# A change to a kernel

A Trainium2 kernel in raw Bass. Each change is traced through the code before it is run; then its result is given, and at the end why.

## The inputs

From the reference program:

~~~python
D_MODEL = 1024
BATCH = 1
SEQ = 512
DEPTH = 2
DEC_BATCH = 1
DEC_SEQ = 64
PAST_LEN = 256
CHUNK = 64
Q_BLOCK = 128
ROPE_THETA = 10000.0
NORM_EPS = 1e-6
NEG_INF = -1e30
A_HEADS = 8
A_D_NOPE = 64
A_D_ROPE = 32
A_D_QK = A_D_NOPE + A_D_ROPE
A_D_V = 64
A_D_CQ = 256
A_D_C = 128
A_COLS = A_D_CQ + A_D_C + A_D_ROPE
B_HEADS = 8
B_HD = 64
B_WIDTH = B_HEADS * B_HD
B_W_LORA = 64
B_A_LORA = 64
B_G_LORA = 128
B_PROJ = 3 * B_WIDTH + B_W_LORA + B_A_LORA + B_G_LORA
B_LN_EPS = 64e-5
C_HEADS = 8
C_KV_HEADS = 2
C_HD = 64
C_IDX_HEADS = 8
C_IDX_D = 64
C_TOPK = 256
C_COLS = C_HEADS * C_HD + 2 * C_KV_HEADS * C_HD + C_IDX_HEADS * C_IDX_D + C_IDX_D + C_IDX_HEADS
D_GROUPS = 4
D_WIDTH = 512
D_SPAN = 128
D_COLS = 2 * D_WIDTH
PEER_HEADS = 8
PEER_N_KEYS = 128
PEER_N_EXPERTS = PEER_N_KEYS * PEER_N_KEYS
PEER_DK = 128
PEER_TOPK = 16
PEER_BLOCK = 128
L0_IN = A_COLS + B_PROJ
L1_IN = C_COLS + D_COLS
L0_OUT_IN = A_HEADS * A_D_V + B_WIDTH
L1_OUT_IN = C_HEADS * C_HD + D_WIDTH
~~~

The reference program's inputs, by name, type and shape:

~~~text
x_prompt: float32 [1, 512, 1024]
x_sample: float32 [1, 64, 1024]
cache_a_ckv: float32 [1, 256, 128]
cache_a_krope: float32 [1, 256, 32]
state_b_wkv: float32 [1, 8, 64, 64]
state_b_shift: float32 [1, 1792]
cache_c_k: float32 [1, 256, 2, 64]
cache_c_v: float32 [1, 256, 2, 64]
cache_c_kidx: float32 [1, 256, 64]
l0_norm_mix: float32 [1024]
l0_w_in: float32 [1024, 2208]
a_q_norm: float32 [256]
a_w_uq: float32 [256, 768]
a_kv_norm: float32 [128]
a_w_ukv: float32 [128, 1024]
a_q_gain: float32 [96]
a_k_gain: float32 [96]
b_mu: float32 [1792]
b_w0: float32 [512]
b_w2: float32 [64, 512]
b_a0: float32 [512]
b_a2: float32 [64, 512]
b_g2: float32 [128, 512]
b_kk: float32 [512]
b_ka: float32 [512]
b_rk: float32 [8, 64]
b_ln_g: float32 [512]
b_ln_b: float32 [512]
l0_w_out: float32 [1024, 1024]
l0_norm_ffn: float32 [1024]
l0_peer_wq: float32 [1024, 1024]
l0_peer_keys: float32 [8, 2, 128, 64]
l0_peer_u: float32 [16384, 1024]
l0_peer_v: float32 [16384, 1024]
l1_norm_mix: float32 [1024]
l1_w_in: float32 [1024, 2376]
c_q_gain: float32 [64]
c_k_gain: float32 [64]
c_kidx_gain: float32 [64]
d_ln_g: float32 [512]
d_ln_b: float32 [512]
d_ws: float32 [4, 128, 128]
d_bs: float32 [4, 128]
l1_w_out: float32 [1024, 1024]
l1_norm_ffn: float32 [1024]
l1_peer_wq: float32 [1024, 1024]
l1_peer_keys: float32 [8, 2, 128, 64]
l1_peer_u: float32 [16384, 1024]
l1_peer_v: float32 [16384, 1024]
~~~

## The kernel

This version passes the check below. Parts that the changes do not touch are left out, as marked.

~~~python
from contextlib import ExitStack
import numpy as np
import concourse.bass as bass
from concourse import mybir
P = 128
F32 = mybir.dt.float32
U32 = mybir.dt.uint32
ALU = mybir.AluOpType
ACT = mybir.ActivationFunctionType
AX = mybir.AxisListType
D = 1024
KD = D // P
SEQ, DEC, PAST = 512, 64, 256
NT = 5
TOK = SEQ + DEC
# ... lines 16 to 27 left out
CHK = 64
NCH = TOK // CHK
# ... lines 30 to 32 left out
NK = 128
PH, PK = 8, 16
# ... lines 35 to 39 left out
class Signal:
    def __init__(self, handle):
        self.h, self.base = handle, 0
    def at(self, n):
        return self.base + n
    def end(self, n):
        self.base += n
class Chain:
    def __init__(self, eng, signal, base=0):
        self.eng, self.s, self.base, self.n = eng, signal, base, 0
# ... lines 50 to 56 left out
class Roots:
    half = None
    def __init__(self, sig):
        self.asked, self.done, self.n = sig("roots_asked"), sig("roots_done"), 0
# ... lines 61 to 76 left out
class Room:
    def __init__(self, flat):
        self.flat, self.at = flat, 0
    def take(self, *shape):
        n = int(np.prod(shape))
        v = self.flat[:, self.at:self.at + n]
        self.at += n
        assert self.at <= self.flat.shape[1]
        if len(shape) == 1:
            return v
        names = "abcd"[:len(shape)]
        return v.rearrange(f"p ({' '.join(names)}) -> p {' '.join(names)}", **dict(zip(names[1:], shape[1:])))
OWN = 3 * (CCOLS + 2 * DW) + 4096 + D + 83
SIDE = OWN - 2 * NT * 512
def encoder(nc, io):
    ctx = ExitStack()
    with ctx:
        def sb(stack, name, shape, dt=F32):
            return stack.enter_context(nc.sbuf_tensor(name, shape, dt))
# ... lines 96 to 101 left out
        bank = [pairs[i // 2][:, 512 * (i % 2):512 * (i % 2) + 512] for i in range(8)]
        X = sb(ctx, "X", [P, NT, D])
# ... lines 104 to 109 left out
        side = own[:, 0:SIDE]
        done = Room(own[:, SIDE:])
        OC, OBT = done.take(NT, 512), done.take(4, PADT)
# ... lines 113 to 121 left out
        def norm(stack, tag, gain, src_load, XN, XT, more_loads=None, place=None):
            with ExitStack() as st:
# ... lines 124 to 126 left out
                xz, sq, xn, tr, ev = (sig(n) for n in ("x_zeroed", "squares", "normed", "transposed", "evacuated"))
# ... lines 128 to 308 left out
        with ExitStack() as st:
            XT = sb(st, "XT", [P, KD, PADT])
            by, big = Room(side), Room(wide)
            W = [(by if i == 3 else big).take(KD, n) for i, n in enumerate((ACOLS, 640, 640, BPROJ - 1280))]
# ... lines 313 to 317 left out
            norm(st, "a", io["l0_norm_mix"], True, X, XT, load_w, place=by.take)
# ... lines 319 to 378 left out
        mla(nc, io, sb, sig, bank, ident, wide, side, PA, OC, attention)
        rwkv(nc, io, sb, sig, bank, pairs, CST, IDN, wide, side, PA, PB, OBT, X)
# ... lines 381 to 383 left out
def mla(nc, io, sb, sig, bank, ident, wide, side, PA, OC, attention):
    st = ExitStack()
    big, by = Room(wide), Room(side)
    QT, KT = big.take(AH, PADT), big.take(AH, KT7 * P)
    V, MSK = by.take(KT7, AH, AV), by.take(NT, 512)
    loaded, stored, dve_chain = sig("loaded"), sig("stored"), sig("dve_chain")
    with ExitStack() as s2:
        gq, gc, gains = by.take(ACQ), by.take(AC), by.take(2, AQK)
        wuq, wukv, CQT = big.take(2, AH * AQK), big.take(AH * (ANOPE + AV)), big.take(2, PADT)
# ... lines 393 to 403 left out
        sq, cn, tr, ev = sig("squares"), sig("normed"), sig("transposed"), sig("evacuated")
# ... lines 405 to 411 left out
        with nc.Block() as block:
            @block.sync
            def _(sp):
                for dst, src in (
# ... lines 416 to 419 left out
                ):
                    sp.dma_start(dst, src).then_inc(gl.h, 16)
                for dst, src in (
# ... lines 423 to 427 left out
                ):
                    sp.dma_start(dst, src).then_inc(loaded.h, 16)
# ... lines 430 to 439 left out
            def _(act):
# ... lines 441 to 453 left out
                def take(u):
                    kind, t, kt = units[u]
                    act.wait_ge(up.h, up.at(u + 1))
                    if u >= 3:
                        act.wait_ge(t2.h, t2.at(u - 2))
                    for b in range(2):
                        src = bank[2 * (u % 2) + b]
                        y = Y[:, u % 3, 4 * b:4 * b + 4, :]
                        if kind == "q":
                            ins = act.activation(y, src[:, 0:384].rearrange("p (h n) -> p h n", h=4), ACT.Copy)
                        else:
                            s4 = src[:, :].rearrange("p (h n) -> p h n", h=4)
                            act.activation(y[:, :, 0:ANOPE], s4[:, :, 0:ANOPE], ACT.Copy)
                            ins = act.activation(V[:, t, 4 * b:4 * b + 4, :], s4[:, :, ANOPE:], ACT.Copy)
                    ins.then_inc(cp.h, 1)
                def give(u):
                    kind, t, kt = units[u]
                    act.wait_ge(t2.h, t2.at(u + 1))
                    dst = QT if kind == "q" else KT
                    for b in range(2):
                        act.activation(dst[0:AQK, 4 * b:4 * b + 4, t * P:(t + 1) * P],
# ... lines 475 to 477 left out
                take(0)
                take(1)
                for u in range(NU):
                    if u + 2 < NU:
                        take(u + 2)
                    give(u)
            @block.vector
            def _(dve):
# ... lines 486 to 495 left out
                def squares(u):
# ... lines 497 to 508 left out
                squares(0)
                for u, (kind, t, kt) in enumerate(units):
                    if u + 1 < NU:
                        squares(u + 1)
# ... lines 513 to 525 left out
            def _(pe):
# ... lines 527 to 533 left out
                def lift(u):
# ... lines 535 to 537 left out
                    for b in range(2):
                        dst = bank[2 * (u % 2) + b]
                        if kind == "q":
                            for k in range(2):
                                m = pe.matmul(dst[:, 0:384], CQT[:, k, t * P:(t + 1) * P],
                                              wuq[:, k, b * 384:(b + 1) * 384], start=(k == 0), stop=(k == 1))
                        else:
                            m = pe.matmul(dst[:, :], LT[:, t * P:(t + 1) * P], wukv[:, b * 512:(b + 1) * 512],
# ... lines 546 to 572 left out
def rotate(dve, ch, y, cs, rc, rs, heads, half, done):
# ... lines 574 to 576 left out
    for a in range(2):
        ch.add(dve.tensor_tensor(rc[:, :, a, :], y4[:, :, a, :], cos.broadcast_to([P, heads, half]), ALU.mult))
        (ch if a else ch.add)(dve.tensor_tensor(rs[:, :, a, :], y4[:, :, 1 - a, :],
                                                sin.broadcast_to([P, heads, half]), ALU.mult))
    ch.add(dve.tensor_tensor(y4[:, :, 0, :], rc[:, :, 0, :], rs[:, :, 0, :], ALU.subtract))
    ins = dve.tensor_tensor(y4[:, :, 1, :], rc[:, :, 1, :], rs[:, :, 1, :], ALU.add)
    if done is None:
        ch(ins)
# ... lines 585 to 592 stand in the diff
        CST[:, 0:128], CST[:, 128:256], CST[:, 256:384], CST[:, 384:512], CST[:, 512:640], CST[:, 640:768])
    stackI = CST[:, 768:832]
    scanm = CST[:, 832:1408]
    loaded, stored, gl = sig("loaded"), sig("stored"), sig("gains_loaded")
    last = NCH - 1
# ... lines 598 to 604 stand in the diff
    VB, TMP, SA = tiles.take(2, 4, P), tiles.take(4, 64), tiles.take(4, 64)
    BV = sb(st, "BV", [P, V_MU + BT])
    oka = sb(st, "oka", [P, 4])
    PC = sb(st, "PCe", [P, NCH, 4])
    ST = sb(st, "STr", [P, 4, 64])
    ys = sb(st, "ys", [P, 2, 4])
    MORE = sb(st, "chunk_more", [P, 13 * 512])
# ... lines 612 to 637 stand in the diff
        "chunk_spread", "masks_ready"))
    made = [sig(f"stage_products{i}") for i in range(LANES)]
    taken = [sig(f"stage_taken{i}") for i in range(LANES)]
    st_sig, y_sig, zs = sig("state_stored"), sig("y_blocks"), sig("state_zeroed")
    steps = sig("dve_chain")
    wl = [sig(f"weights_loaded{i}") for i in range(2)]
    PRODUCTS = 17
    roots = Roots(sig)
    def count(c, k):
        return c // LANES * PRODUCTS + min(k, 16)
    def produced(eng, c, k):
        lane = c % LANES
        eng.wait_ge(made[lane].h, made[lane].at(count(c, k) + 1))
    def chunk_turns(eng_stages):
        return [(FIRST + LAG * c + k, 0, c, k) for c in range(NCH) for k in eng_stages]
# ... lines 653 to 664 stand in the diff
        return b[:, 0:256].rearrange("p (q n) -> p q n", q=4)
    def four(pe, b, lhs, rhs, n=P):
        for p in range(4):
            m = pe.matmul(b[:, p * n:(p + 1) * n], lhs[:, p, :], rhs[:, p, :], start=True, stop=True)
        return m
    def heads(x, t):
        n = widths[t]
        return x[:, 0:4 * n].rearrange("p (q n) -> p q n", q=4)
    def by_chunk(x):
        return x.rearrange("p q (c n) -> p c q n", n=64)
    def mixed(t, first, count):
        n = widths[t]
        return XS[:, first * n:(first + count) * n].rearrange("p (f n) -> p f n", f=count)
    def now(t):
        a = 1 + t * P if t < 4 else SEQ + 2
        return PB[:, :, a:a + widths[t]]
    def previous(t):
        a = t * P if t < 4 else SEQ + 1
        return PB[:, :, a:a + widths[t]]
    def pe_tile(pe, t, name):
        n = widths[t]
# ... lines 686 to 704 stand in the diff
            pe.wait_ge(rt.h, rt.at(t + 1))
            pe.matmul(bank[7][:, 0:4 * n], onesbd, T1[:, 0:4 * n], start=True, stop=True).then_inc(sp2.h, 1)
        else:
            pe.wait_ge(vb.h, vb.at(2 * t + 2))
            pe.wait_ge(zg.h, zg.at(3 * t + 3))
            for c in range(chunks[t]):
                for p in range(4):
                    o = (4 * c + p) * 64
                    m = pe.matmul(bank[6][:, o:o + 64], VB[:, c, p, :], stackI, start=True, stop=True)
            m.then_inc(vm.h, 1)
    def act_tile(act, t, name):
        n = widths[t]
        cols = slice(t * P, t * P + n)
        if name == "lora_in":
            act.wait_ge(sh.h, sh.at(t + 1))
            LW, LG = mixed(t, 12, 1)[0:64, 0, :], mixed(t, 13, 1)[:, 0, :]
# ... lines 721 to 734 stand in the diff
            act.wait_ge(d1.h, d1.at(t + 1))
            f = slice(0, 4 * n)
            act.activation(T0[:, f], T2[:, f], ACT.Exp, scale=-DECAY).then_inc(e1.h, 1)
            act.activation(T4[:, f], T1[:, f], ACT.Exp, scale=-DECAY).then_inc(e1.h, 1)
            act.activation(T5[:, f], T1[:, f], ACT.Exp, scale=DECAY).then_inc(e1.h, 1)
        elif name == "sqrt":
            act.wait_ge(sp1.h, sp1.at(t + 1))
            act.activation(KQ[:, 0:4 * n], bank[7][:, 0:4 * n], ACT.Sqrt, bias=eps).then_inc(rt.h, 1)
        else:
            act.wait_ge(vm.h, vm.at(t + 1))
            if t >= 3:
                produced(act, 2 * t - 5, 15)
            act.activation(VC[t % 3][:, 0:chunks[t], :, :].rearrange("p c q n -> p (c q n)"),
                           bank[6][:, 0:256 * chunks[t]], ACT.Copy).then_inc(vcp.h, 1)
    def dve_tile(dve, ch, t, name):
        n, tt = widths[t], dve.tensor_tensor
        f = slice(0, 4 * n)
        R, K, V = (mixed(t, 4 * i, 4) for i in range(3))
        lead = lambda v, m: BV[:, v:v + m].unsqueeze(2).broadcast_to([P, m, n])
        k4 = lambda x: heads(x, t)
        def before():
            dve.wait_ge(steps.h, steps.at(ch.n))
# ... lines 757 to 763 stand in the diff
            before()
            ch.add(tt(mixed(t, 0, BT), mixed(t, 0, BT), lead(V_MU, BT), ALU.mult))
        elif name == "add":
            before()
# ... lines 768 to 773 stand in the diff
            tt(KQ[:, f], KK[:, f], KK[:, f], ALU.mult).then_inc(d2.h, 1)
        elif name == "scan":
            dve.wait_ge(zg.h, zg.at(3 * t + 1))
            if t:
                dve.wait_ge(sp2.h, sp2.at(t))
            before()
            ch.add(dve.tensor_tensor_scan(T1[:, f], scanm[:, f], T0[:, f], 0.0, ALU.mult, ALU.add))
            before()
            tt(T2[:, f], T1[:, f], T0[:, f], ALU.subtract).then_inc(d1.h, 1)
        elif name == "decayed":
            dve.wait_ge(e1.h, e1.at(3 * t + 2))
            if t >= 2:
                produced(dve, 2 * t - 3, 2)
            ch.add(tt(RHS[t % 2][:, 0:chunks[t], :, 1, :], by_chunk(R), by_chunk(k4(T4)), ALU.mult))
            ch.add(dve.tensor_copy(PC[:, 2 * t:2 * t + chunks[t], :],
                                   k4(T4).rearrange("p q (c n) -> p c q n", n=64)[:, :, :, 63]))
        elif name == "v_blocks":
# ... lines 791 to 794 left out
            for h in range(2):
                q = slice(64 * h, 64 * h + 64)
                dve.tensor_copy(VB[q, 0:chunks[t], :, 64 * h:64 * h + 64], by_chunk(V[q, :, :])).then_inc(vb.h, 1)
        elif name == "norm":
            dve.wait_ge(rt.h, rt.at(t + 1))
            ch.add(dve.reciprocal(KQ[:, f], KQ[:, f]))
            before()
            ch.add(dve.scalar_tensor_tensor(KK[:, f], KK[:, f], -1.0, KQ[:, f], ALU.mult, ALU.mult))
            before()
            ch.add(tt(RHS[t % 2][:, 0:chunks[t], :, 0, :], by_chunk(k4(KK)), by_chunk(k4(T0)), ALU.mult))
        elif name == "key":
            dve.wait_ge(zg.h, zg.at(3 * t + 2))
            dve.wait_ge(e1.h, e1.at(3 * t + 3))
            ch.add(tt(k4(T2), k4(T3), lead(V_KA, 4), ALU.mult))
            before()
            ch.add(tt(k4(T2), k4(T2), oka[:, :].unsqueeze(2).broadcast_to([P, 4, n]), ALU.add))
            before()
            ch.add(tt(K, K, k4(T2), ALU.mult))
        elif name == "blocks":
            before()
            ch.add(dve.scalar_tensor_tensor(T3[:, f], KK[:, f], -1.0, T3[:, f], ALU.mult, ALU.mult))
            ch.add(tt(KS[t % 2][:, 0:chunks[t], :, :], by_chunk(K), by_chunk(k4(T5)), ALU.mult))
            before()
            tt(BS[t % 2][:, 0:chunks[t], :, :], by_chunk(k4(T3)), by_chunk(k4(T5)), ALU.mult).then_inc(ready.h, 1)
        elif name == "bonus":
            before()
            ch.add(tt(k4(T1), R, lead(V_RK, 4), ALU.mult))
            before()
            tt(k4(T1), k4(T1), K, ALU.mult).then_inc(d4.h, 1)
        else:
            dve.wait_ge(sp2.h, sp2.at(t + 1))
# ... lines 826 to 832 stand in the diff
            return
        if count(c, k):
            pe.wait_ge(taken[lane].h, taken[lane].at(2 * count(c, k)))
        if k in (0, 1):
            if k == 0:
                pe.wait_ge(spread.h, spread.at(c + 1))
            for p in range(4):
                m = pe.matmul(w.both[:, p, 0:192], (w.BB, w.KB)[k][:, p, :],
                              RHS[t % 2][:, i, p, :, :].rearrange("p a n -> p (a n)"), start=True, stop=True)
        elif k == 2:
            m = four(pe, b[0], w.AR[:, :, 0, :], BS[t % 2][:, i, :, :], 64)
        elif k == 3:
            four(pe, b[0], w.Dt, w.Dg)
            m = four(pe, b[1], w.Dg, w.Dt)
        elif k == 4:
            four(pe, b[0], w.D2, w.D2T)
            m = four(pe, b[1], w.D2T, w.ID)
        elif k == 5:
            four(pe, b[0], w.D2T, w.D2)
            m = four(pe, b[1], w.D4T, w.W1)
        elif k == 6:
            m = four(pe, b[0], w.D4, w.D4T)
        elif k == 7:
            m = four(pe, b[0], w.D8T, w.W2)
        elif k == 8:
            for p in range(4):
                m = pe.transpose(b[1][:, p * P:(p + 1) * P], w.W1[:, p, :], ident)
        elif k == 9:
            m = four(pe, b[0], w.O, w.WT)
        elif k == 10:
            m = four(pe, b[1], w.NT, w.W1)
        elif k in (11, 12):
            m = four(pe, b[(k + 1) % 2], w.NT, w.W2)
        elif k == 13:
# ... lines 867 to 869 left out
            if c == last:
                pe.wait_ge(loaded.h, loaded.at(32))
            for p in range(4):
                o = b[0][:, p * 64:(p + 1) * 64]
                pe.matmul(o, w.AR[:, p, 0, :], ST[:, p, :], start=True, stop=False)
                m = pe.matmul(o, w.M2[:, p, 0, :], VC[t % 3][:, i, p, :], start=False, stop=True)
        elif k == 14:
            m = four(pe, b[1], w.W2, TMP, 64)
        elif k == 15:
            for p in range(4):
                o = b[1][:, p * 64:(p + 1) * 64]
                pe.matmul(o, w.Bt[:, p, :], SA[:, p, :], start=True, stop=False)
                pe.matmul(o, w.Kt[:, p, :], VC[t % 3][:, i, p, :], start=False, stop=True)
                o = b[0][:, p * 64:(p + 1) * 64]
                pe.matmul(o, w.AR[:, p, 1, :], ST[:, p, :], start=True, stop=False)
                pe.matmul(o, w.M1[:, p, :], SA[:, p, :], start=False, stop=False)
                m = pe.matmul(o, w.M2[:, p, 1, :], VC[t % 3][:, i, p, :], start=False, stop=True)
        else:
            pe.wait_ge(y_sig.h, y_sig.at(c + 1))
            for p in range(4):
# ... lines 890 to 896 stand in the diff
        if k == -1:
            act.wait_ge(ready.h, ready.at(t + 1))
            if c < LANES:
# ... lines 900 to 905 stand in the diff
                act.activation(w.BB[q, :, o], BS[t % 2][q, i, :, :], ACT.Copy)
                ins = act.activation(w.KB[q, :, o], KS[t % 2][q, i, :, :], ACT.Copy)
            ins.then_inc(spread.h, 1)
            return
        if k in (0, 1):
            act.wait_ge(taken[lane].h, taken[lane].at(2 * count(c, k) + 1))
            for q, o in halves:
                ins = act.activation((w.Bt, w.Kt)[k][q, :, o], w.both[q, :, 128:192], ACT.Copy)
            ins.then_inc(taken[lane].h, 1)
            return
        copies = {3: [(w.D2, v4(b[0])), (w.D2T, v4(b[1]))], 4: [(w.D4T, v4(b[0]))],
                  5: [(w.D4, v4(b[0]))], 6: [(w.D8T, v4(b[0]))],
                  8: [(w.WT, v4(b[1]))], 9: [(w.NT, v4(b[0]))],
                  13: [(TMP, v64(b[0]))], 14: [(SA, v64(b[1]))]}.get(k, [])
        if copies:
            produced(act, c, k)
            for dst, src in copies:
# ... lines 923 to 929 stand in the diff
        if k in (3, 6, 8, 9, 13, 14):
            return
        parts = 1 if k in (0, 1, 4, 5) else 2
        if k == 16:
            roots.get(dve)
            for h in range(2):
                q = slice(64 * h, 64 * h + 64)
                ins = tt(YB[q, :, 64 * h:64 * h + 64], w.YC[q, :, :],
# ... lines 938 to 942 left out
        produced(dve, c, k)
        halves = [(slice(64 * h, 64 * h + 64), slice(64 * h, 64 * h + 64)) for h in range(2)]
        if k == 0:
            if c == 0:
                dve.wait_ge(masked.h, masked.at(2))
            for q, o in halves:
                for dst, a, mask in ((w.Dg, 0, mask16), (w.O, 0, maskO), (w.M1, 1, maskI)):
                    ins = tt(dst[q, :, o], w.both[q, :, 64 * a:64 * a + 64],
# ... lines 951 to 953 left out
        elif k == 1:
            for q, o in halves:
                for a, mask in ((0, maskS), (1, maskI)):
                    ins = tt(w.M2[q, :, a, o], w.both[q, :, 64 * a:64 * a + 64],
# ... lines 958 to 960 left out
        elif k == 2:
            for q, o in halves:
                ins = tt(w.Dt[q, :, o], b[0][q, 0:256].rearrange("p (q n) -> p q n", q=4),
# ... lines 964 to 966 left out
            ins = tt(w.ID, w.Dg, ident.unsqueeze(1).broadcast_to([P, 4, P]), ALU.add)
        elif k == 4:
            ins = tt(w.W1, v4(b[1]), w.ID, ALU.add)
        elif k == 5:
            ins = tt(w.W2, v4(b[1]), w.W1, ALU.add)
        elif k == 7:
            ins = tt(w.W1, v4(b[0]), w.W2, ALU.add)
        elif k == 10:
            ins = tt(w.W2, v4(b[1]), w.W1, ALU.add)
        elif k in (11, 12):
            ins = tt(w.W2, v4(b[(k + 1) % 2]), w.W1, ALU.add)
        elif k == 15:
            if c == last:
# ... lines 980 to 986 left out
            tt(w.YC, v64(b[0]), ys[:, 0, :].unsqueeze(2).broadcast_to([P, 4, 64]),
               ALU.subtract).then_inc(taken[lane].h, 2)
            dve.wait_ge(taken[lane].h, taken[lane].at(2 * count(c, k) + 2))
            ch(tt(w.YQ, w.YC, w.YC, ALU.mult))
            ch(dve.tensor_reduce(ys[:, 1, :], w.YQ, AX.X, ALU.add))
            roots.send(dve.tensor_scalar(ys[:, 1, :], ys[:, 1, :], 1.0 / BHD, BLN_EPS, ALU.mult, ALU.add))
            return
        else:
            for p in range(4):
                ins = dve.tensor_scalar(w.YQ[:, p, :], b[1][:, p * 64:(p + 1) * 64], BV[:, V_LG + p:V_LG + p + 1],
# ... lines 997 to 999 left out
            ins.then_inc(taken[lane].h, 2)
            dve.wait_ge(taken[lane].h, taken[lane].at(2 * count(c, k) + 2))
            before()
            dve.wait_ge(d5.h, d5.at(c // 2 + 1))
            o = OBT[:, :, c * 64:c * 64 + 64]
            ch(tt(o, o, w.YQ, ALU.add))
            ch.add(tt(o, o, G[:, :, c * 64:c * 64 + 64], ALU.mult))
            return
        ins.then_inc(taken[lane].h, parts)
    with nc.Block() as block:
        @block.sync
        def _(sp):
            sp.dma_start(BV[:, :], io["bvec"]).then_inc(loaded.h, 16)
            sp.wait_ge(zc.h, zc.at(1))
# ... lines 1014 to 1019 stand in the diff
                k = slice(4 * i, 4 * i + 4)
                sp.dma_start(WO[:, k, :], wv[:, k, :]).then_inc(wl[i].h, 16)
            sp.wait_ge(st_sig.h, st_sig.at(last))
            sp.dma_start(io["out_b_wkv_p"], ST[:, :, :]).then_inc(stored.h, 16)
            produced(sp, last - 1, 15)
            sp.wait_ge(stored.h, stored.at(16))
            sp.dma_start(ST[:, :, :], io["wkv_t"]).then_inc(loaded.h, 16)
            sp.wait_ge(st_sig.h, st_sig.at(NCH))
            sp.dma_start(io["out_b_wkv_s"], ST[:, :, :]).then_inc(stored.h, 16)
            sp.wait_ge(stored.h, stored.at(32))
        @block.gpsimd
# ... lines 1031 to 1039 stand in the diff
        @block.tensor
        def _(pe):
            pe.wait_ge(gl.h, gl.at(48))
            pe.wait_ge(zs.h, zs.at(2))
            for _, tile, x, y in pe_turns:
                if tile:
                    pe_tile(pe, x, y)
                else:
# ... lines 1048 to 1056 left out
        def _(dve):
# ... lines 1058 to 1064 left out
            dve.memset(YB, 0.0).then_inc(zs.h, 1)
# ... lines 1066 to 1069 left out
            for _, tile, x, y in dve_turns:
                if tile:
                    dve_tile(dve, ch, x, y)
                else:
                    dve_stage(dve, ch, x, y)
            steps.end(ch.n)
    roots.end()
    for lane in range(LANES):
# ... lines 1078 to 1084 stand in the diff
SETS = ((0, 1, 4), (2, 3))
PASSES = [(layer, t) for layer in range(2) for half in SETS for t in half]
GROUPS = [(j, h) for j, (layer, t) in enumerate(PASSES) for h in range(4 if t == 4 else PH)]
NG = len(GROUPS)
S_ALL = NG * SLOTS
ENDS = [SLOTS * (1 + max(g for g in range(NG) if GROUPS[g][0] == j)) for j in range(len(PASSES))]
def of_slot(s):
    return PASSES[GROUPS[s // SLOTS][0]]
# ... lines 1093 to 1104 left out
class Experts:
    def __init__(self, io, sig, bank, ident, X, XN, QP, KB, ring, take):
        self.io, self.bank, self.ident = io, bank, ident
        self.X, self.XN, self.QP, self.KB, self.ring = X, XN, QP, KB, ring
        self.IOT, self.FOLD = take([PK]), take([DEC])
        self.SC, self.SW = take([2, NK]), take([2, NK])
        self.TS, self.TF = take([2, PK]), take([2, PK])
        self.CA, self.CW = take([PK, PK]), take([PK * PK])
        self.BS, self.BF = take([PK]), take([2, PK])
        self.OH, self.SEL, self.EF = take([2, PK, PK]), take([2, PK]), take([PK])
        self.NM, self.GX, self.GS, self.GT = take([1]), take([PK]), take([2]), take([3, PK])
        self.HD, self.HG, self.WG = take([2, SLOTS]), take([2, SLOTS]), take([2, SLOTS])
        self.DG = take([4, P])
        self.TI, self.BP, self.BQ, self.EI = take([2, PK], U32), take([PK], U32), take([2, PK], U32), take([2, PK], U32)
        self.scored, self.copied, self.searched, self.best, self.exped, self.experts = (sig(n) for n in (
            "key_scores", "key_scores_copied", "key_scores_searched", "best_known", "gate_exps", "experts_known"))
        self.gates, self.dots, self.gelus, self.weights, self.diagonals = (sig(n) for n in (
            "gates_known", "u_dots", "gelus", "weights_known", "diagonals"))
        self.v_tensor, self.v_vector, self.summed = sig("v_on_tensor"), sig("v_on_vector"), sig("sums_added")
        self.steps = sig("route_steps")
        self.gathered = [sig(f"gathered{i}") for i in range(RING)]
    def pe_route(self, pe, g):
# ... lines 1127 to 1131 left out
        if t == 4:
            for odd in range(2):
                m = pe.matmul(out, self.QP[:, 4, 2 * h + odd, :], self.KB[:, 2 * h + odd, :],
                              start=(odd == 0), stop=(odd == 1))
        else:
            m = pe.matmul(out, self.QP[:, t, h, :], self.KB[:, h, :], start=True, stop=True)
# ... lines 1138 to 1147 left out
    def dve_route(self, dve, ch, g):
# ... lines 1149 to 1221 left out
        dve.tensor_scalar(self.GT[:, g % 3, :], self.GX, GS[:, 1:2], None, ALU.mult).then_inc(self.gates.h, 1)
# ... lines 1223 to 1251 left out
    def dve_sum(self, dve, j):
# ... lines 1253 to 1257 left out
        for half in range(2):
            q = slice(512 * half, 512 * half + 512)
            dve.tensor_tensor(self.X[0:n, t, q], self.bank[1 + half][0:n, :], self.X[0:n, t, q],
                              ALU.add).then_inc(self.summed.h, 1)
    def act_pair(self, act, s):
# ... lines 1263 to 1266 left out
        if k == 0:
            act.wait_ge(self.gates.h, g + 1)
# ... lines 1269 to 1297 left out
class Banks:
    def __init__(self, sig, bank, first):
        self.tile = {first + i: bank[first + i] for i in range(8 - first)}
        self.written = {b: sig(f"bank{b}_written") for b in self.tile}
        self.emptied = {b: sig(f"bank{b}_emptied") for b in self.tile}
        self.taken = {b: 0 for b in self.tile}
# ... lines 1304 to 1324 left out
class Layer1:
    def __init__(self, io, sig, banks, ident, X, XN, QP, experts, own, keep, tiles, base, plan, before):
        self.io, self.banks, self.ident, self.X, self.XN, self.QP, self.ex = io, banks, ident, X, XN, QP, experts
        self.tiles, self.before, self.nt = tiles, before, len(tiles)
        self.sample = self.nt - 1 if 4 in tiles else None
        self.KT, self.IKT, self.VV, self.WT, self.DB, self.RT, self.gn = keep
# ... lines 1331 to 1334 left out
        at = [0]
        def cut(buf, count, shape):
            at[0] += count
            v = buf[:, at[0] - count:at[0]]
            names = "abcd"[:len(shape)]
            sizes = dict(zip(names[1:], shape[1:]))
            return v.rearrange(f"p ({' '.join(names)}) -> p {' '.join(names)}", **sizes) if len(shape) > 1 else v
        self.PC = cut(own, nt * CCOLS, [nt, CCOLS])
        self.OD = cut(own, nt * 2 * DW, [nt, 2 * DW])
        if two:
            self.lg, self.lb = cut(own, DW, [DW]), cut(own, DW, [DW])
            self.ET = cut(own, 1024, [2, 512])
        at[0] = 3 * (CCOLS + 2 * DW)
        self.W = [cut(own, 2048, [2048]) for _ in range(2)]
        self.GM = cut(own, D, [D])
        self.IW, self.hs, self.ms, self.ss = cut(own, 24, [3, 8]), cut(own, 33, [3, 11]), cut(own, 6, [3, 2]), cut(own, 6, [2, 3])
        self.M8, self.nmx, self.den, self.rden = (cut(own, n, [n]) for n in (8, 2, 2, 2))
# ... lines 1352 to 1369 left out
        if two:
            self.SCO, self.WK, self.LG = qp[:, 0:512], qp[:, 512:1024], pair(qp, 1024)
        else:
# ... lines 1373 to 1375 left out
            self.WK, self.SCO, self.LG = xn[:, 4 * big:5 * big], qp[:, 1536:1536 + big], pair(q4, 0)
# ... lines 1377 to 1380 left out
        counts = dict(squares=2 * nt, means=2 * nt, roots=2 * nt, normed=2 * nt, slab0=144, slab1=144, head_means=nt,
# ... lines 1382 to 1395 left out
    def plan(self, base, scale, c, prep, heads, gap, top, att, pace, norm2, out, o, query, q, ln):
# ... lines 1397 to 1414 left out
        for i in range(nt):
# ... lines 1416 to 1427 left out
            pe.append((x + 6.5, "mix", i))
            for k in range(2):
                dve.append((x + 8 + .5 * k, "gate", i, k))
        for i in range(nt):
            x = heads + gap * i
            for b in range(5):
                pe.append((x + b, "heads", i, b))
                act.append((x + b + 1.6, "heads", i, b))
# ... lines 1436 to 1461 left out
        if self.sample is not None:
            dve.append((out + NO * nt * o + 2, "zero"))
            dve.append((heads + gap * self.sample, "keep_v"))
# ... lines 1465 to 1476 left out
        pick = {"turn": lambda w, i, b: 3 + (2 * i + b) % 4, "in": lambda g, i, k: 3 + (g * nt + i) % 5, "mix": lambda i: 7, "heads": lambda i, b: 3 + (5 * i + b) % 2,
                "index": lambda i, h: 3 + h % 2, "scores": lambda i, h: 5, "probs": lambda i, h: 6, "values": lambda i, h: 7,
                "out_turn": lambda i, b: 3 + (2 * i + b) % 3, "out": lambda g, i, k: 3 + (g * nt + i) % 5, "query": lambda g, i, k: 3 + (4 * g + i) % 5}
        self.at = {}
# ... lines 1481 to 1501 left out
    def sp(self, sp):
# ... lines 1503 to 1526 left out
        if self.sample is not None:
            self.slab_end(sp, NC + ND - 1)
            kvw = io["cache_c_v"][0].rearrange("(k p) h n -> p k (h n)", p=P)
            for dst, src in ((self.KTs[:, :, 0:2 * P], io["ck_t"]), (self.IKTs[:, 0:2 * P], io["kidx_t"]),
                             (self.VVs[:, 0:2, :, :].rearrange("p k h n -> p k (h n)"), kvw)):
                sp.dma_start(dst, src).then_inc(self.cl.h, 16)
# ... lines 1533 to 1559 left out
    def pe(self, pe, kind, *key):
# ... lines 1561 to 1582 left out
        elif kind == "mix":
            i, = key
            pe.wait_ge(self.vn.h, self.vn.at(i + 1))
            for g in range(4):
                q = slice(g * P, (g + 1) * P)
                m = pe.matmul(out[:, q], self.WT[:, g, :], self.OD[:, i, DW + g * P:DW + g * P + P], start=True, stop=True)
        elif kind == "heads":
# ... lines 1590 to 1593 left out
        elif kind == "index":
            i, h = key
            b.spent(pe, self.at["heads", i, 4])
# ... lines 1597 to 1601 left out
        elif kind == "scores":
            i, h = key
            b.spent(pe, self.at["heads", i, 4])
# ... lines 1605 to 1618 left out
        elif kind == "out_turn":
            i, half = key
            b.spent(pe, self.at["values", nt - 1, 7])
            b.spent(pe, self.at["mix", i])
# ... lines 1623 to 1648 left out
    def act(self, act, kind, *key):
# ... lines 1650 to 1659 left out
        elif kind == "xt":
            w, i, half = key
            src = b.get(act, self.at["turn", w, i, half]).rearrange("p (k n) -> p k n", k=4)
            if w == 0:
                dst = self.QP[:, self.tiles[i], 4 * half:4 * half + 4, :]
            else:
                act.wait_ge(self.st.h, self.st.at(self.stores()))
                dst = self.XQ[:, 4 * half:4 * half + 4, i * P:(i + 1) * P]
            ins = act.activation(dst, src, ACT.Copy)
# ... lines 1669 to 1678 left out
        elif kind == "heads":
            i, part = key
            t = self.tiles[i]
            src = b.get(act, self.at["heads", i, part])
# ... lines 1683 to 1693 left out
            b.empty(ins, self.at["heads", i, part])
        elif kind == "relu":
# ... lines 1696 to 1700 left out
            ins = act.activation(self.LG[:, u % 2, 0:self.n[i]], src[:, 0:self.n[i]], ACT.Relu)
# ... lines 1702 to 1828 left out
    def dve(self, dve, ch, kind, *key):
# ... lines 1830 to 1846 left out
        elif kind == "gate":
            i, k = key
            src = b.get(dve, self.at["mix", i])
            for g in (2 * k, 2 * k + 1):
                q = slice(g * P, (g + 1) * P)
                ins = dve.scalar_tensor_tensor(self.OD[:, i, q], src[:, q], self.DB[:, g:g + 1], self.OD[:, i, q],
                                               ALU.add, ALU.mult)
            if k:
                b.empty(ins, self.at["mix", i])
        elif kind == "score":
# ... lines 1857 to 1864 left out
            dve.scalar_tensor_tensor(self.SCO[:, 0:n], self.LG[:, u % 2, 0:n], self.IW[:, i, h:h + 1],
# ... lines 1866 to 1915 left out
class Layer0:
    def __init__(self, io, sig, banks, ident, X, XN, QP, experts, side, late, OC, OBT, plan):
        self.io, self.banks, self.ident, self.X, self.XN, self.QP, self.ex = io, banks, ident, X, XN, QP, experts
        self.OC, self.OBT, self.before = OC, OBT, None
        room = Room(side)
        self.W = [room.take(HK, 512) for _ in range(2)]
        self.GM, self.ss = room.take(D), room.take(NT)
        self.XQ = Room(late).take(KD, 512)
        counts = dict(squares=4, means=4, roots=4, normed=4, slab0=16 * (NO + NQ) // 2, slab1=16 * (NO + NQ) // 2,
                      half_slabs=(NO + NQ) // 2, x_doubled=16, queries_zeroed=1)
        def span(name):
            s = sig("mixer_" + name)
            mark = Signal(s.h)
            mark.base = s.base
            s.end(counts[name])
            return mark
        self.sq, self.mn, self.rt, self.xn, self.sl0, self.sl1, self.hs_, self.xd, self.qz = (span(n) for n in counts)
        self.plan(**plan)
    def plan(self, out, o, norm, step, query, q):
        pe, act, dve, pool = [], [], [], []
        for i in range(4):
# ... lines 1937 to 1944 left out
            x = norm + step * i
# ... lines 1946 to 1966 left out
        self.at = {}
# ... lines 1968 to 2088 left out
class Beside:
    def __init__(self, mixers, name):
        self.turns = [(m, x) for m in mixers for x in m.todo[name]]
        self.n = 0
# ... lines 2093 to 2097 left out
def tail(nc, io, sb, sig, bank, ident, half, X, own, ring, OC, OBT):
    st = ExitStack()
    XN = sb(st, "XN", [P, NT, D])
    QP = sb(st, "QP", [P, NT, PH, P])
    KB = sb(st, "KY", [P, PH + 1, 2 * NK])
    keep = sb(st, "keep", [P, 2048 + 512 + 4 + NT * 64 + 3 * CHD])
    flat = own[:, :]
    whole = Room(ring[:, :, :].rearrange("p r n -> p (r n)"))
    WO, WQ = whole.take(KD, D), whole.take(KD, D)
    wo, wq, gl = [sig(f"weights_loaded{i}") for i in range(2)], sig("weights_loaded2"), sig("gains_loaded")
    xl, tr, ot, mm_, ad, sq, mn, rt, xn, xt, qm, ev = (sig(n) for n in (
        "loaded", "transposed", "heads_turned", "products", "added", "squares", "roots_asked", "roots_done", "normed",
# ... lines 2110 to 2113 left out
    KT = k0[:, 0:1024].rearrange("p (a n) -> p a n", a=2)
    IKT = k0[:, 1024:1536]
    VV = k0[:, 1536:2048].rearrange("p (k a n) -> p k a n", k=4, a=2)
    WT = k0[:, 2048:2560].rearrange("p (g n) -> p g n", g=4)
# ... lines 2118 to 2121 left out
    def take(shape, dt=F32):
        named[0] += 1
        v = sb(st, f"route{named[0]}", [P] + shape, dt)
        return v[tuple(slice(None) for _ in range(len(shape) + 1))]
    ex = Experts(io, sig, bank, ident, X, XN, QP, KB, ring, take)
    banks = Banks(sig, bank, 3)
    rest = Layer0(io, sig, banks, ident, X, XN, QP, ex, flat[:, 0:SIDE], flat[:, SIDE:], OC, OBT, PLAN_0)
    keeps = (KT, IKT, VV, WT, DB, RT, gn)
    mixers = [rest]
    for tiles, base, plan in ((SETS[0], 324, PLAN_A), (SETS[1], 580, PLAN_B)):
        mixers.append(Layer1(io, sig, banks, ident, X, XN, QP, ex, flat, keeps, tiles, base, plan, mixers[-1]))
# ... lines 2133 to 2140 left out
    with nc.Block() as block:
        @block.sync
        def _(sp):
# ... lines 2144 to 2147 left out
            def keys(layer):
                kv = io[f"keys_t{layer}"]
                for i in range(2):
                    q, n = slice(64 * i, 64 * i + 64), slice(NK * i, NK * i + NK)
                    sp.dma_start(KB[q, 0:PH, n], kv[:, i].rearrange("h d n -> d h n")).then_inc(kl.h, 16)
                    sp.dma_start(KB[q, PH, n], kv[0, i]).then_inc(kl.h, 16)
# ... lines 2154 to 2157 left out
            for dst, src in ((WT, io["dws_t"]), (DB, io["dbs_t"]), (RT, io["rope_c"]),
# ... lines 2159 to 2161 left out
                sp.dma_start(dst, src).then_inc(ol.h, 16)
# ... lines 2163 to 2178 left out
        def _(pool):
            pool.memset(KB[:, :, :], 0.0).then_inc(kz.h, 1)
# ... lines 2181 to 2185 left out
            pool.affine_select(out=WT, in_=WT, compare_op=ALU.is_ge, fill=0.0, base=0,
# ... lines 2187 to 2333 left out
PLAN_0 = dict(out=9, o=2.85, norm=48.5, step=3, query=66, q=2.5)
PLAN_A = dict(scale=1.0, c=2.3, prep=53, heads=80, gap=16, top=[0, .95, 1.1], att=[96, 126, 142], pace=2.0,
              norm2=189.5, out=168.5, o=1.9, query=201.2, q=1.4, ln=81.5)
PLAN_B = dict(scale=1.0, c=3.0, prep=48.5, heads=72, gap=34, top=[1.3, 1.8], att=[114, 152], pace=3.0, norm2=224,
# ... lines 2338 to 2352 left out
def _constants():
# ... lines 2354 to 2357 left out
    scan = np.ones(TOK)
    scan[::CHK] = 0
    cst = np.concatenate([
        blk, blk & lt, blk & le, b16, ~b16, b16 & (i[:, None] > i[None, :]),
        (i[:, None] % 64) == np.arange(64)[None, :], np.broadcast_to(scan, (P, TOK))], axis=1).astype(np.float32)
# ... lines 2363 to 2376 left out
def kernel(**inputs):
# ... lines 2378 to 2381 left out
    ins = {k: a[k] for k in _AS_THEY_ARE}
# ... lines 2383 to 2406 left out
    for name, _ in _OUTS:
# ... lines 2408 to 2410 left out
        elif "shift" in name:
# ... lines 2412 to 2414 left out
~~~

## The check

Each version is built for the chip and then run in the instruction-level simulator with its race detector on. The run must end, and the outputs must be finite and agree with the reference within bounds. A version can fail by a data race, a semaphore race, a deadlock, NaN or inf, wrong values, a read of memory that it has not written, or a refusal by the build. The simulator fills memory that was never written with NaN and refuses most reads of bytes that still belong to an earlier tile.

## Change 1, to the kernel above

~~~diff
--- before.py
+++ after.py
@@ -585,8 +585,8 @@
     else:
         ins.then_inc(done.h, 1)
 V_W0, V_A0, V_KK, V_KA, V_RK, V_LG, V_LB, V_MU = 0, 4, 8, 12, 16, 20, 24, 28
-LANES, LAG, STAGES = 2, 9, 18
-FIRST, AHEAD = 14, 15
+LANES, LAG, STAGES = 3, 6, 18
+FIRST, AHEAD = 14, 13.5
 def rwkv(nc, io, sb, sig, bank, pairs, CST, IDN, wide, side, PA, PB, OBT, X):
     ident, eps = IDN[:, 0:128], IDN[:, 129:130]
     onesbd, maskS, maskI, mask16, maskO, mask16L = (
@@ -598,7 +598,8 @@
     st = ExitStack()
     temps, tiles = Room(wide[:, 0:KD * D]), Room(wide[:, KD * D:])
     W2A, G2, XS = temps.take(2, BW), temps.take(BW), temps.take(BT * P)
-    T0, T1, T2, T3, T4, T5, KK, KQ = (temps.take(4 * P) for _ in range(8))
+    T0, T1, T2, T3, T4, T5, KK = (temps.take(4 * P) for _ in range(7))
+    KQ = T1
     RHS = [tiles.take(2, 4, 3, 64) for _ in range(2)]
     BS, KS = ([tiles.take(2, 4, 64) for _ in range(2)] for _ in range(2))
     VC = [tiles.take(2, 4, 64) for _ in range(3)]
@@ -612,26 +613,31 @@
     XF = X[:, :, :].rearrange("p t d -> p (t d)")
     AF = PA[:, :, :].rearrange("p t n -> p (t n)")
     G = XF[:, 0:4 * PADT].rearrange("p (q n) -> p q n", q=4)
-    cut = lambda buf, n: [buf[:, 512 * i:512 * i + 512].rearrange("p (q n) -> p q n", q=4) for i in range(n)]
-    slabs = cut(MORE, 13) + cut(side, 14) + cut(XF[:, 4608:], 1)
+    four_of = lambda x: x.rearrange("p (q n) -> p q n", q=4)
+    cut = lambda buf, n: [four_of(buf[:, 512 * i:512 * i + 512]) for i in range(n)]
+    slabs = cut(MORE, 13) + cut(side[:, 2048:], 10) + cut(XF[:, 4608:], 1)
     doubles = [buf[:, a:a + 1024].rearrange("p (q a n) -> p q a n", q=4, a=2)
-               for buf, a in ((XF, 2560), (XF, 3584), (AF, 0), (AF, 1024))]
-    YB = slabs.pop()
+               for buf, a in ((XF, 2560), (XF, 3584), (AF, 0), (AF, 1024), (side, 0), (side, 1024))]
+    Dt, Dg = (four_of(temps.take(512)) for _ in range(2))
     widths = [P if t < 4 else DEC for t in range(NT)]
     chunks = [2 if t < 4 else 1 for t in range(NT)]
+    several = lambda n: [slabs.pop() for _ in range(n)]
+    ARs, M2s, M1s, Bts, Kts = doubles[0:3], doubles[3:6], several(3), several(3), several(3)
+    Os, W1s, W2s = several(2), several(2), several(2)
+    BB, KB, ID, D2, D2T, WT, NTs, YY, YB = several(9)
+    flat = YY.rearrange("p q n -> p (q n)")
     class Work:
-        def __init__(self, lane):
-            self.AR, self.M2 = doubles[2 * lane:2 * lane + 2]
-            (self.BB, self.KB, self.M1, self.Bt, self.Kt, self.Dt, self.Dg, self.O, self.ID, self.D2, self.D2T, self.W1,
-             self.W2) = slabs[13 * lane:13 * lane + 13]
-            self.D4, self.D4T, self.D8T = self.Dt, self.Dg, self.ID
-            self.WT, self.NT = self.D2, self.D2T
-            flat = self.W1.rearrange("p q n -> p (q n)")
-            self.YC, self.YQ = (flat[:, 256 * i:256 * i + 256].rearrange("p (q n) -> p q n", q=4) for i in range(2))
-            self.blocks = [self.AR, self.M2, self.BB, self.KB, self.M1, self.Bt, self.Kt, self.Dt, self.Dg, self.O]
+        def __init__(self, c):
+            self.AR, self.M2, self.M1, self.Bt, self.Kt = (x[c % 3] for x in (ARs, M2s, M1s, Bts, Kts))
+            self.O, self.W1, self.W2 = (x[c % 2] for x in (Os, W1s, W2s))
+            self.BB, self.KB, self.Dt, self.Dg, self.ID, self.D2, self.D2T = BB, KB, Dt, Dg, ID, D2, D2T
+            self.D4, self.D4T, self.D8T, self.WT, self.NT = Dt, Dg, ID, WT, NTs
+            self.YC, self.YQ = (four_of(flat[:, 256 * i:256 * i + 256]) for i in range(2))
+            lane = c % LANES
             self.b = bank[2 * lane:2 * lane + 2]
             self.both = pairs[lane][:, :].rearrange("p (q n) -> p q n", q=4)
-    work = [Work(i) for i in range(LANES)]
+    work = [Work(c) for c in range(NCH)]
+    zeroed = ARs + M2s + M1s + Bts + Kts + Os + [BB, KB, Dt, Dg]
     (sh, tn, za, zg, zc, d1, e1, d2, sp1, d4, sp2, d5, vb, vm, vcp, rt, ready, spread, masked) = (sig(n) for n in (
         "shifted", "lora_in", "lora_out", "gates_taken", "zeroed", "summed", "exps", "kk_squared", "kk_sums",
         "bonus_in", "bonus_sums", "bonus_done", "v_blocks", "v_turned", "v_copied", "kk_norms", "tile_ready",
@@ -653,12 +659,13 @@
     def tile_turns(when):
         return [(FIRST - AHEAD + 2 * LAG * t + x, 1, t, name) for t in range(NT) for name, x in when]
     pe_turns = sorted(chunk_turns(range(0, STAGES)) + tile_turns((
-        ("lora", 3.2), ("sums", 6.4), ("bonus", 12.2), ("turn_v", 12.4))), key=lambda x: x[:2])
+        ("lora", 3.2), ("lora_g", 4.2), ("sums", 7), ("turn_v", 8.4), ("bonus", 10.8))), key=lambda x: x[:2])
     act_turns = sorted(chunk_turns(range(-1, STAGES)) + tile_turns((
-        ("lora_in", 2.6), ("lora_out", 3.8), ("exps", 5.6), ("sqrt", 6.6), ("v_copy", 13.2))), key=lambda x: x[:2])
+        ("lora_in", 2.6), ("lora_out", 3.8), ("gates", 4.8), ("exps", 5.6), ("sqrt", 7.6), ("v_copy", 9.2))),
+        key=lambda x: x[:2])
     dve_turns = sorted(chunk_turns(range(0, STAGES)) + tile_turns((
-        ("shift", 0), ("mix", .8), ("add", 1.6), ("squares", 3), ("scan", 4.6), ("decayed", 6.2), ("v_blocks", 7),
-        ("norm", 8), ("key", 9), ("blocks", 10), ("bonus", 11), ("out", 13))), key=lambda x: x[:2])
+        ("shift", 0), ("mix", .8), ("add", 1.6), ("scan", 4.6), ("squares", 6.2), ("decayed", 6.8), ("v_blocks", 7.6),
+        ("norm", 8.2), ("key", 8.9), ("blocks", 9.6), ("bonus", 10.2), ("out", 11.8))), key=lambda x: x[:2])
     def v4(b):
         return b[:, :].rearrange("p (q n) -> p q n", q=4)
     def v64(b):
@@ -686,19 +693,22 @@
         if name == "lora":
             pe.wait_ge(tn.h, tn.at(2 * t + 2))
             if t:
-                pe.wait_ge(zg.h, zg.at(3 * t))
                 pe.wait_ge(vcp.h, vcp.at(t))
-            LW, LG = mixed(t, 12, 1)[:, 0, :], mixed(t, 13, 1)[:, 0, :]
+                pe.wait_ge(d5.h, d5.at(t))
+            for i in range(2):
+                for p in range(4):
+                    m = pe.matmul(bank[6 + i][:, p * n:(p + 1) * n], W2A[:, i, p * P:(p + 1) * P],
+                                  mixed(t, 12, 1)[:, 0, :], start=True, stop=True)
+                m.then_inc(za.h, 1)
+        elif name == "lora_g":
+            pe.wait_ge(zg.h, zg.at(3 * t + 1))
             for p in range(4):
-                w, o = slice(p * P, (p + 1) * P), slice(p * n, (p + 1) * n)
-                pe.matmul(bank[4][:, o], W2A[:, 0, w], LW, start=True, stop=True)
-                pe.matmul(bank[5][:, o], W2A[:, 1, w], LW, start=True, stop=True)
-                m = pe.matmul(bank[6][:, o], G2[:, w], LG, start=True, stop=True)
+                m = pe.matmul(bank[6][:, p * n:(p + 1) * n], G2[:, p * P:(p + 1) * P], mixed(t, 13, 1)[:, 0, :],
+                              start=True, stop=True)
             m.then_inc(za.h, 1)
         elif name == "sums":
             pe.wait_ge(d2.h, d2.at(t + 1))
-            if t:
-                pe.wait_ge(d5.h, d5.at(t))
+            pe.wait_ge(zg.h, zg.at(3 * t + 2))
             pe.matmul(bank[7][:, 0:4 * n], onesbd, KQ[:, 0:4 * n], start=True, stop=True).then_inc(sp1.h, 1)
         elif name == "bonus":
             pe.wait_ge(d4.h, d4.at(t + 1))
@@ -721,14 +731,16 @@
             act.activation(LW, LW, ACT.Tanh).then_inc(tn.h, 1)
             act.activation(LG, LG, ACT.Sigmoid).then_inc(tn.h, 1)
         elif name == "lora_out":
-            act.wait_ge(za.h, za.at(t + 1))
             if t:
                 act.wait_ge(ready.h, ready.at(t))
             for i, (dst, col) in enumerate(((T0, V_W0), (T3, V_A0))):
+                act.wait_ge(za.h, za.at(3 * t + i + 1))
                 for p in range(4):
-                    ins = act.activation(heads(dst, t)[:, p, :], bank[4 + i][:, p * n:(p + 1) * n], ACT.Sigmoid,
+                    ins = act.activation(heads(dst, t)[:, p, :], bank[6 + i][:, p * n:(p + 1) * n], ACT.Sigmoid,
                                          bias=BV[:, col + p:col + p + 1])
                 ins.then_inc(zg.h, 1)
+        elif name == "gates":
+            act.wait_ge(za.h, za.at(3 * t + 3))
             act.activation(G[:, :, cols], bank[6][:, 0:4 * n].rearrange("p (q n) -> p q n", q=4),
                            ACT.Copy).then_inc(zg.h, 1)
         elif name == "exps":
@@ -757,7 +769,7 @@
         if name == "shift":
             if t:
                 dve.wait_ge(d5.h, d5.at(t))
-                dve.wait_ge(za.h, za.at(t))
+                dve.wait_ge(za.h, za.at(3 * t))
             before()
             ch.add(tt(mixed(t, 0, BT), previous(t), now(t), ALU.subtract))
         elif name == "mix":
@@ -768,6 +780,7 @@
             tt(mixed(t, 0, BT), mixed(t, 0, BT), now(t), ALU.add).then_inc(sh.h, 1)
         elif name == "squares":
             dve.wait_ge(sh.h, sh.at(t + 1))
+            dve.wait_ge(e1.h, e1.at(3 * t + 3))
             before()
             ch.add(tt(k4(KK), K, lead(V_KK, 4), ALU.mult))
             before()
@@ -826,7 +839,7 @@
             tt(OBT[:, :, t * P:t * P + n], bank[7][:, 0:4 * n].rearrange("p (q n) -> p q n", q=4), V,
                ALU.mult).then_inc(d5.h, 1)
     def pe_stage(pe, c, k):
-        lane, w = c % LANES, work[c % LANES]
+        lane, w = c % LANES, work[c]
         t, i = c // 2, c % 2
         b = w.b
         if k == 16:
@@ -890,7 +903,7 @@
                 m = pe.matmul(b[1][:, p * 64:(p + 1) * 64], YB[:, p, :], stackI, start=True, stop=True)
         m.then_inc(made[lane].h, 1)
     def act_stage(act, c, k):
-        lane, w = c % LANES, work[c % LANES]
+        lane, w = c % LANES, work[c]
         t, i = c // 2, c % 2
         b = w.b
         halves = [(slice(64 * h, 64 * h + 64), slice(64 * h, 64 * h + 64)) for h in range(2)]
@@ -900,6 +913,8 @@
                 act.wait_ge(zc.h, zc.at(3))
             else:
                 produced(act, c - LANES, 15)
+            if c:
+                produced(act, c - 1, 1)
             for q, o in halves:
                 for a in range(2):
                     act.activation(w.AR[q, :, a, o], RHS[t % 2][q, i, :, a, :], ACT.Copy)
@@ -923,7 +938,7 @@
                 ins = act.activation(dst, src, ACT.Copy)
             ins.then_inc(taken[lane].h, 1 if k in (4, 5) else 2)
     def dve_stage(dve, ch, c, k):
-        lane, w = c % LANES, work[c % LANES]
+        lane, w = c % LANES, work[c]
         b, tt = w.b, dve.tensor_tensor
         def before():
             dve.wait_ge(steps.h, steps.at(ch.n))
@@ -1014,6 +1029,7 @@
             for dst, src in ((W2A[0:64, 0, :], io["b_w2"]), (W2A[64:P, 1, :], io["b_a2"]), (G2, io["b_g2"])):
                 sp.dma_start(dst, src).then_inc(gl.h, 16)
             sp.wait_ge(d5.h, d5.at(NT))
+            produced(sp, last, 7)
             WO = Room(wide).take(KD, D)
             wv = io["l0_w_out"].rearrange("(k p) n -> p k n", p=P)
             for i in (1, 0):
@@ -1031,9 +1047,8 @@
         def _(pool):
             pool.memset(W2A, 0.0).then_inc(zc.h, 1)
             pool.memset(VB, 0.0).then_inc(zc.h, 1)
-            for w in work:
-                for x in w.blocks:
-                    ins = pool.memset(x, 0.0)
+            for x in zeroed:
+                ins = pool.memset(x, 0.0)
             ins.then_inc(zc.h, 1)
             for c in range(NCH):
                 roots.give(pool, c, ys[:, 1, :])
@@ -1078,7 +1093,7 @@
         n = len(range(lane, NCH, LANES)) * PRODUCTS
         made[lane].end(n), taken[lane].end(2 * n)
     y_sig.end(NCH), st_sig.end(NCH), zs.end(2), loaded.end(32), gl.end(48), masked.end(2), zc.end(3), spread.end(NCH), stored.end(32)
-    for s, n in ((sh, 1), (tn, 2), (za, 1), (zg, 3), (d1, 1), (e1, 3), (d2, 1), (sp1, 1), (d4, 1), (sp2, 1), (d5, 1),
+    for s, n in ((sh, 1), (tn, 2), (za, 3), (zg, 3), (d1, 1), (e1, 3), (d2, 1), (sp1, 1), (d4, 1), (sp2, 1), (d5, 1),
                  (vb, 2), (vm, 1), (vcp, 1), (rt, 1), (ready, 1)):
         s.end(n * NT)
     st.close()
~~~

### Trace

1. Hunks in diff order.
 - Constants: three lanes, LAG 6, AHEAD 13.5.
 - `KQ = T1`, one temp fewer.
 - Work buffers recut: AR, M2, M1, Bt, Kt in threes, O, W1, W2 in twos, the rest single. Dt and Dg move into `temps`. `zeroed` replaces `w.blocks`.
 - Turn tables: "lora_g" and "gates" are new, "squares" comes after "scan", "turn_v" before "bonus".
 - "lora" now uses banks 6 and 7, with `za` counted three per tile; "sums" swaps a `d5` wait for `zg`.
 - "shift" waits `za.at(3 * t)`; "squares" adds an `e1` wait.
 - `work[c]` in all three stage functions; a `produced(act, c - 1, 1)` wait at k=-1.
 - SP waits `produced(sp, last, 7)` before loading WO.
 - The pool memset loop, and the `za` end count.

2. Space. `temps` holds 8192 columns: 1024 + 512 + 14·128 = 3328, seven temps make 6912, Dt and Dg make 7936. It fits. `slabs` holds 13 + 10 + 1 = 24; the pops are 9, then 6, then 9, also 24. SIDE is 3·(1352+1024) + 4096 + 1024 + 83 − 5120 = 7211, and 2048 + 5120 = 7168 are cut. The six doubles are XF 2560 and 3584, AF 0 and 1024, and side 0 and 1024, with none overlapping. G ends at XF column 2560, and the remaining XF slab starts at 4608.

3. Lane counts. Chunks 0 to 8 give each lane three chunks, 51 products. `count(8, 7) + 1` = 2·17 + 8 = 42 on lane 2. The end values use `len(range(lane, NCH, LANES))`, which agrees. Lane 2 takes banks 4 and 5, from which "lora" withdraws; tiles use only 6 and 7.

4. Single buffers: can chunk c+1, six turns behind, overwrite chunk c? Dg is written by DVE at k=0 and then holds D4T, read last by `four(pe, b[0], w.D4, w.D4T)` at k=6. Chunk c+1's k=0 falls on that very turn, for c=0 turn 20. The stable sort puts chunk c first on PE. DVE of c+1 waits for `made` of its k=0, issued after c's k=6, and the Trainium skill's tensor-engine page says matmuls start and complete in program order. The write is therefore after the read. Dt follows two turns later.

5. ID/D8T: ACT writes D8T at k=6, PE reads it at k=7, and c+1 writes ID at its k=2, c's turn 8, after its own product. D2 and D2T are last read at k=5 and rewritten at turn 9. WT is read at 9 and rewritten at 14. NT is read up to 12 and rewritten at 15. YC and YQ live from 15 to 17 and are next written at 21, both on DVE. YB: DVE passes `produced(dve, c, 17)` before it writes the next YB at turn 22.

6. BB and KB are written by ACT at k=-1, c's turn 5 for the next chunk. The readers are PE k=0 and k=1, and `produced(act, c - 1, 1)` stands ahead of the copies. Does AR wait too? The `produced(act, c - LANES, 15)` line covers it, as its last read is k=15. Pairs: O is read at 9 and rewritten at 12; W1 is read at 10 and rewritten at 16; W2 is read at 14 and rewritten at 17. Triples reuse after 18 turns, past k=15.

7. Half-written operands need zero off-diagonal blocks. `zeroed` names AR, M2, M1, Bt, Kt, O, BB, KB, Dt and Dg. ACT waits `zc.at(3)` for c below 3, and the later stages follow `spread`. D4 and D4T are full copies of block-diagonal products, so Dt and Dg keep exact zeros for the next chunk. ID, D2, W1, W2, WT and NT are written whole before a read.

8. `KQ = T1`. Scan writes T1 and T2; exps reads T1 twice, ending in `e1.at(3t+3)`. "squares" waits for exactly that before writing KQ. Sums reads it, sqrt rewrites it after `sp1`, norm reads it after `rt`, and bonus writes T1 later on the same queue behind `before()`. The next scan waits `sp2.at(t)`, after the PE read of T1. K is still raw at squares, since "key" comes later.

9. Bank 6 over tile t: lora half 0, ACT read (`zg` 3t+1), lora_g, gates (`zg` 3t+3), turn_v, v_copy (`vcp`), next lora waits `vcp.at(t)`. For t=1 the values are za 4, zg 4, za 6, zg 6. Bank 7: lora half 1, ACT read (`zg` 3t+2), sums, sqrt (`rt`), bonus, DVE out (`d5`), next lora waits `d5.at(t)`. Each hand-over has its wait, so neither bank is shared by two engines.

10. G is now copied later, in "gates"; is the DVE read at k=17 ordered after it? That read waits `d5`, out waits `sp2`, and PE issues bonus after turn_v, which waited `zg.at(3 * t + 3)`. The reordering of turn_v before bonus carries the order. XS for the next tile: `za.at(3 * t)` covers lora_g's read of LG.

11. Deadlock check by turn numbers, tile base 0.5+12t. ACT lora_in 2.6, PE 3.2, ACT 3.8, lora_g 4.2, gates 4.8, scan 4.6, exps 5.6, squares 6.2, sums 7, sqrt 7.6, norm 8.2, v_blocks 7.6, turn_v 8.4, v_copy 9.2, bonus on DVE 10.2 and PE 10.8, out 11.8, next shift 12: every wait points to a smaller number. Across kinds: chunk 2t at k=-1 is turn 13+12t, while blocks ends at 10.1+12t. Decayed at 7.3+12t waits on turn 12t−2. v_copy at 9.7+12t waits on 12t−1. ACT k=-1 at 6c+13 waits on 6c+11 and 6c+9. PE k=0 at 6c+14 needs c−3's k=17 at 6c+13. No cycle appears.

12. WO overwrites the first 8192 columns of `wide`, now holding Dt and Dg too. `d5.at(NT)` ends the tiles; chunk 8's last touch is PE k=6, and `produced(sp, last, 7)` is later. That product is at turn 69 and does not need the `loaded` wait of k=13, turn 75; SP's following `st_sig.at(last)` is at turn 71. SP cannot block itself.

13. RHS, BS, KS by t%2: decayed waits `produced(dve, 2 * t - 3, 2)`, the last reader; norm and blocks follow on DVE. The two extra semaphores cannot be totalled from the printed lines, and lines 867–869 and 791–794 are left out, untouched.

14. The riskiest new access is the rewriting of the single Dg on the turn when PE still reads D4T; PE program order plus the k=0 product wait closes it. No fault was found, and the forecast is a clean run.

Verdict before the run: it passes the check (chance of passing: 85 in 100).

### Result

The version passed the check. It also gave the right result on a Trainium2 chip.

## Why change 1 passed

A near version deadlocked:

~~~text
DeadlockException: Deadlock detected!
simulate(): machine quiescent with 38 timeline(s) still parked — deadlock:
  core 0 I-2405: parked on SemWait { wait: SyncWait { sync_type: semaphore, id: 143, ant_name: Some("bonus_done"), wait_mode: sem_ge_imm, wait_value: Some(5), wait_reg: None }, receive_overhead_ns: 0 }
  core 0 I-2442: parked on SemWait { wait: SyncWait { sync_type: semaphore, id: 112, ant_name: Some("roots_asked"), wait_mode: sem_ge_imm, wait_value: Some(20), wait_reg: None }, receive_overhead_ns: 35 }
[cut]
~~~

From that version to this one:

~~~diff
--- before.py
+++ after.py
@@ -660,5 +660,5 @@
         return [(FIRST - AHEAD + 2 * LAG * t + x, 1, t, name) for t in range(NT) for name, x in when]
     pe_turns = sorted(chunk_turns(range(0, STAGES)) + tile_turns((
-        ("lora", 3.2), ("lora_g", 4.2), ("sums", 7), ("turn_v", 8.4), ("bonus", 12))), key=lambda x: x[:2])
+        ("lora", 3.2), ("lora_g", 4.2), ("sums", 7), ("turn_v", 8.4), ("bonus", 10.8))), key=lambda x: x[:2])
     act_turns = sorted(chunk_turns(range(-1, STAGES)) + tile_turns((
         ("lora_in", 2.6), ("lora_out", 3.8), ("gates", 4.8), ("exps", 5.6), ("sqrt", 7.6), ("v_copy", 9.2))),
@@ -666,5 +666,5 @@
     dve_turns = sorted(chunk_turns(range(0, STAGES)) + tile_turns((
         ("shift", 0), ("mix", .8), ("add", 1.6), ("scan", 4.6), ("squares", 6.2), ("decayed", 6.8), ("v_blocks", 7.6),
-        ("norm", 8.6), ("key", 9.4), ("blocks", 10.2), ("bonus", 11), ("out", 13))), key=lambda x: x[:2])
+        ("norm", 8.2), ("key", 8.9), ("blocks", 9.6), ("bonus", 10.2), ("out", 11.8))), key=lambda x: x[:2])
     def v4(b):
         return b[:, :].rearrange("p (q n) -> p q n", q=4)
~~~

The change sets `LAG` to 6, so `2 * LAG * t` spaces tiles 12 turns apart instead of 18. "shift" of tile t runs on the vector queue at offset 0 and waits `dve.wait_ge(d5.h, d5.at(t))`. That count comes only from "out" of tile t-1, on the same queue: `ALU.mult).then_inc(d5.h, 1)`. So the offset of "out" must not exceed 12 (at a tie the stable sort keeps tile t-1 first). The line `("out", 11.8)` keeps it so, since 0.5 + 11.8 = 12.3 precedes tile 1's shift at 12.5.

The near version had `("out", 13)`: tile 0's out at 13.5, behind tile 1's shift at 12.5. The vector queue then waits for its own later instruction.

The message fits. I-2405 waiting for `bonus_done` 5 is likely SP's `sp.wait_ge(d5.h, d5.at(NT))`, if the semaphore's base is 0. I-2442, on `roots_asked` 20, is likely the pool's `roots.give`, starved because the vector queue stopped. The vector wait itself is not in the printed part of the message.

In the kernel before the change, out at 13 lay below the spacing of 18. The rule is that a queue cannot wait for its own later instruction.

The trace in hindsight. The forecast was right. Step 11 decided it: "out 11.8, next shift 12" is the comparison that the near version broke with 13. It listed this among the other offsets without saying that both instructions sit on one queue, where a reversed order is certain to hang.

One count in step 6 is wrong: `W1` is last read not at 10 but at 12, by the vector engine's `ins = tt(w.W2, v4(b[(k + 1) % 2]), w.W1, ALU.add)` for k 11 and 12. The conclusion stands: PE waits for k=12's `taken` before its k=13, and the vector engine waits for PE's k=15 product, by `produced(dve, c, k)` at turn 15, before the rewrite at 16. The other steps hold. Recounted: `temps` 7936 columns, 24 slabs, SIDE 7211, `count(8, 7) + 1` = 42, next chunk's `ID` write at c's turn 8, turns 69, 71 and 75.

Step 13 left the semaphore total and lines 867–869 and 791–794 open. The pass settles the build's room for the two extra semaphores and that the left-out lines hold no fault in these runs. The buffer reuse of steps 4 to 6 came through both the simulator run and the chip run.

To carry over. When a software-pipelined schedule is given a shorter spacing, compare each stage's offset with the new spacing wherever the next iteration's early stage waits, on the same queue, for an increment from this iteration's late stage.
